# A change to a kernel

A Trainium2 kernel in raw Bass. Each change is traced through the code before it is run; then its result is given, and at the end why.

## The inputs

From the reference program:

~~~python
D_MODEL = 2048
BATCH = 1
SEQ = 128
DEPTH = 2
DEC_BATCH = 1
DEC_SEQ = 128
PAST_LEN = 128
GRID_W = 64
N_MIXERS = 2
NA_HEADS = 16
NA_HEAD_DIM = D_MODEL // NA_HEADS
NA_WIN_ROWS = 8
NA_WIN_COLS = 16
GLA_HEADS = 4
GLA_KEY_DIM = D_MODEL // 2
GLA_VAL_DIM = D_MODEL
GLA_DK = GLA_KEY_DIM // GLA_HEADS
GLA_DV = GLA_VAL_DIM // GLA_HEADS
GLA_GATE_RANK = 16
GLA_GATE_NORM = 16.0
GLA_CHUNK = 64
D_FF = 4 * D_MODEL
ROPE_THETA = 10000.0
EPS = 1e-6
ATTN_Q_BLOCK = 128
N_NA_LAYERS = (DEPTH + 1) // 2
N_GLA_LAYERS = DEPTH // 2
NEG_INF = -1e30
kernel_name = 'hybrid_natten_gla_diffusion_step'
_drawn_inputs = setup_inputs
def setup_inputs(seed: int = 0) -> dict:
    key = jax.random.key(seed)
    ks = jax.random.split(key, 24)
    nrm = lambda k, shape, s: jax.random.normal(k, shape, jnp.float32) * s
    d = D_MODEL
    return {
        'x_prompt': nrm(ks[0], (BATCH, SEQ, d), 1.0),
        'x_sample': nrm(ks[1], (DEC_BATCH, DEC_SEQ, d), 1.0),
        'cache_na_k': nrm(ks[2], (DEC_BATCH, N_NA_LAYERS, NA_HEADS, PAST_LEN, NA_HEAD_DIM), 1.0),
        'cache_na_v': nrm(ks[3], (DEC_BATCH, N_NA_LAYERS, NA_HEADS, PAST_LEN, NA_HEAD_DIM), 1.0),
        'state_gla': nrm(ks[4], (DEC_BATCH, N_GLA_LAYERS, 2, GLA_HEADS, GLA_DK, GLA_DV), 1.0),
        'c': nrm(ks[5], (DEC_BATCH, d), 1.0),
        'c_ctx': nrm(ks[6], (d,), 1.0),
        'w_ada': nrm(ks[7], (DEPTH, d, 6 * d), 0.5 * d ** -0.5),
        'b_ada': nrm(ks[8], (DEPTH, 6 * d), 0.01),
        'norm_g': 1.0 + nrm(ks[9], (DEPTH, 4, d), 0.01),
        'w_qkv_na': nrm(ks[10], (N_NA_LAYERS, d, 3 * d), d ** -0.5),
        'w_o_na': nrm(ks[11], (N_NA_LAYERS, d, d), d ** -0.5),
        'rpb_na': nrm(ks[12], (N_NA_LAYERS, NA_HEADS, 2 * NA_WIN_ROWS - 1, 2 * NA_WIN_COLS - 1), 0.1),
        'w_qkvg_gla': nrm(ks[13], (N_GLA_LAYERS, d, 2 * GLA_KEY_DIM + 2 * GLA_VAL_DIM), d ** -0.5),
        'w_a1_gla': nrm(ks[14], (N_GLA_LAYERS, 2, d, GLA_GATE_RANK), d ** -0.5),
        'w_a2_gla': nrm(ks[15], (N_GLA_LAYERS, 2, GLA_GATE_RANK, GLA_KEY_DIM), GLA_GATE_RANK ** -0.5),
        'b_a_gla': nrm(ks[16], (N_GLA_LAYERS, 2, GLA_KEY_DIM), 0.1),
        'g_head_gla': 1.0 + nrm(ks[17], (N_GLA_LAYERS, GLA_DV), 0.01),
        'w_o_gla': nrm(ks[18], (N_GLA_LAYERS, GLA_VAL_DIM, d), GLA_VAL_DIM ** -0.5),
        'w1_mlp': nrm(ks[19], (DEPTH, d, D_FF), d ** -0.5),
        'w2_mlp': nrm(ks[20], (DEPTH, D_FF, d), D_FF ** -0.5),
    }
def setup_inputs(seed=0):
    import zlib
    import numpy as np
    out = dict(_drawn_inputs(seed))
    spreads = {}
    factors = {'state_gla': 15.741,
     'norm_g': 3.66,
     'rpb_na': 4.019,
     'g_head_gla': 64.0,
     'cache_na_k': 8.0,
     'cache_na_v': 8.0}
    for name, (base, spread) in spreads.items():
        noise = np.random.default_rng([zlib.crc32(name.encode()), seed]).standard_normal(out[name].shape)
        drawn = base * np.exp(spread * noise) if base else spread * noise
        out[name] = __import__('jax').numpy.asarray(drawn.astype(out[name].dtype))
    for name, factor in factors.items():
        out[name] = (out[name] * factor).astype(out[name].dtype)
    return out
~~~

## The kernel

This version passes the check below. Parts that the changes do not touch are left out, as marked.

~~~python
import concourse.bass as bass
from concourse import mybir
from contextlib import ExitStack
import numpy as np
P = 128
D = 2048
KC = D // P
TOK = 128
T2 = 2 * TOK
FF = 4 * D
HID_GROUPS = FF // D
ADA = 6 * D
UNIT_ROWS = 1024
UKC = UNIT_ROWS // P
UC = 256
UNIT = UKC * UC
# ... lines 17 to 47 left out
    after = [s > t, s < t]
# ... lines 49 to 58 left out
def build_program(nc, x_prompt, x_sample, cache_na_k, cache_na_v, state_gla, c, c_ctx, w_ada, b_ada, norm_g,
# ... lines 60 to 70 left out
    with ctx:
# ... lines 72 to 85 left out
        RAW = sb("RAW", [P, 2, UNIT])
        WHI = sb("WHI", [P, 4, UNIT], f32r)
        WLO = sb("WLO", [P, 4, UNIT], f32r)
        ADW = sb("ADW", [P, 2, UNIT])
# ... lines 90 to 129 left out
        FIRST = [x.rearrange("p (c n) -> p c n", c=4) for x in (
            ADW[:, 0, :], ADW[:, 1, :], SCR[:, 2 * S4:2 * S4 + UNIT], SCR[:, 2 * S4 + UNIT:3 * S4])]
# ... lines 132 to 143 left out
        NB = D // UC // 2
# ... lines 145 to 147 left out
        PU = NB + 2
# ... lines 149 to 153 left out
        A_WO1 = A_QKV1 + 2 * NB
        A_MLP1 = A_WO1 + 3
        A_END = 2 * ADA // UC
        BETWEEN = {0: A_MLP0 - 1, 1: A_QKV1 - 1, 2: A_MLP1 - 1}
        QUAD_UNITS = [A_MLP0 + GU * g + PU for g in range(QUADS0)] + [A_MLP1 + SKIP, A_END - QU]
        assert A_MLP1 + SKIP + 2 * QU - 1 == A_END
        raw_in = [sem("raw_in0"), sem("raw_in1")]
        key_in = [sem("key_in0"), sem("key_in1")]
        hi_done = sem("hi_done")
        lo_done = sem("lo_done")
        unit0_used = sem("unit0_used")
        block_done = sem("block_done")
        bank_free = sem("bank_free")
        ada_in = [sem("ada_in0"), sem("ada_in1")]
        first_in = [sem(f"first_in{v}") for v in range(4)]
        first_out = sem("first_out")
        first_used, first_copied = sem("first_used"), sem("first_copied")
        first_sel, first_mod = sem("first_sel"), sem("first_mod")
        ada0_used = sem("ada0_used")
        ada_done = sem("ada_done")
        row_ready = sem("row_ready")
        row_out = sem("row_out")
        rows_in, rows_summed, rows_turned = sem("rows_in"), sem("rows_summed"), sem("rows_turned")
        mod_done = sem("mod_done")
        square_done = sem("square_done")
        hid_hi = sem("hid_hi")
        hid_done = sem("hid_done")
        h_ready = sem("h_ready")
        squared, crossed = sem("squared"), sem("crossed")
        SQUARES = [("x", -1, n, b) for n in range(4) for b in range(2)]
        for f in range(4):
            parts = ("y0", "x0", "y1", "x1", "y2", "x2", "g0", "g1", "x3", "g2")
            SQUARES += [(x, f, int(n), b) for x, n in parts for b in range(2) if x == "y" or f < 3]
            SQUARES += [(x, f, 3, b) for b in range(2) for x in "yg" if x == "y" or f < 3]
        SQUARED = {key: number + 1 for number, key in enumerate(SQUARES)}
        sumsq = sem("sumsq")
        std_ready = sem("std_ready")
        x_ready = sem("x_ready")
        xn_ready = sem("xn_ready")
        mod_x = sem("mod_x")
        mod_xs = sem("mod_xs")
        hm_hi = sem("hm_hi")
        y_zero = sem("y_zero")
        MAIN = psum[0:4]
        ROWB = psum[4]
        ROWS_TB = psum[5]
        YB = [psum[0:2], psum[6:8]]
        WIDE = [psum[0:2], psum[2:4]]
        GAIN_TB = psum[2]
        PROMPT_TB, SAMPLE_TB = [psum[4], psum[6]], [psum[5], psum[7], psum[2], psum[3]]
        BETWEEN_ROWB = psum[1]
        GAIN_ROW = WINM[0:2 * KC, :]
        GAINY = [x[:, 0:S4].rearrange("p (b n) -> p b n", b=2) for x in (TMP, TMP, SCR, TMP)]
        XJUNK = [x[:, S4 + 4 * YC:S4 + 6 * YC].rearrange("p (b n) -> p b n", b=2) for x in (TMP, TMP, SCR)]
        YG3 = [x[:, S4 + 6 * YC:S4 + 8 * YC].rearrange("p (b n) -> p b n", b=2) for x in (TMP, TMP, SCR, TMP)]
        YJUNK = [x[:, S4:S4 + 2 * YC].rearrange("p (b n) -> p b n", b=2) for x in (TMP, TMP, SCR, TMP)]
        gain_rows = nc.dram_tensor("gain_rows", [4, 2, D], f32, kind="Internal").ap()
        EVAC_INCS = (2, 2, 3, 1)
        gain_ready, gain_turned, gain_row = sem("gain_ready"), sem("gain_turned"), sem("gain_row")
        gain_stored, gain_in, y_gained = sem("gain_stored"), sem("gain_in"), sem("y_gained")
        diag_ready = sem("diag_ready")
        prompt_turned, sample_turned = sem("prompt_turned"), sem("sample_turned")
        prompt_xn, sample_xn = sem("prompt_xn"), sem("sample_xn")
        PLAN_WO0, PLAN_WO, PLAN_V = ((0, 1), (2, 3), (4, 5), ()), ((0,), (1,), (), ()), ((0, 1), (2, 3), (4, 5), (6, 7))
        PLAN_MLP = ((0,), (1,), (), ())
        def out_units(g, n, a):
            return () if a is None else tuple((g * PU + (a + NB + at), g * GU + (a + NB + at)) for at in PLAN_MLP[n])
        mod_rows = nc.dram_tensor("mod_rows", [2 * ADA // UC, 2, 2, 4, P], f32, kind="Internal").ap()
        FLUSHES = [(A_QKV0, 32, A_WO0, 0), (32, 40, 40, 0), (40, 64, 64 - 2 * QU, 2), (64, 80, A_WO1, QUADS0),
                   (80, 88, 88 - SKIP, QUADS0), (88, A_END, A_MLP1, QUADS0 + QUADS1)]
        FLUSH_AT = {(0, 0): 0, (0, 3): 1, (1, 0): 2, (2, 0): 3, (2, 3): 4, (3, 0): 5}
        ROWS = CB[:, 512:1024]
        ROWSUM_T = CB[:, 1024:1024 + P]
        QROW = CB[:, 1152:1152 + UC]
        PICK = [CB[:, 1408 + 32 * b:1440 + 32 * b] for b in range(2)]
        XF = X[:, :, :].rearrange("p b n -> p (b n)")
        QN = QU * UC
        QACC = [XF[:, QN * b:QN * b + QN] for b in range(2)]
        QH = QN
        QTILE = [XF[:, 2 * QN + QH * q:2 * QN + QH * q + QH] for q in range(2 * QN // QH)]
        x_park = nc.dram_tensor("x_park", [P, 2 * D], f32, kind="Internal").ap()
        quad_in = [sem(f"quad_in{q}") for q in range(2 * QN // QH)]
# ... lines 236 to 242 stand in the diff
        x_parked, x_back, pick_ready = sem("x_parked"), sem("x_back"), sem("pick_ready")
        NORM_OF = ((0, 0, 1, 2), (1, 0, 3, 5), (2, 1, 1, 2), (3, 1, 3, 5))
        def rows_stored(a):
            return a * 32 - A_QKV0 * 32
        def gained(f, b, n):
            return YG3[f][:, b, :] if n == YN - 1 else Y[:, b, YC * n:YC * n + YC]
        def norm_number(f, b, pre):
            return 4 * f + 2 * b + 1 + pre if f < 3 else 4 * f + b + 1
        def output_base(m):
            return m + 4 * NB * (HID_GROUPS - 1) + 2 * NB
        def evacuated(m0, n, b):
            return m0 * 2 + (4 + 2 * sum(EVAC_INCS[:n]) + EVAC_INCS[n] * (b + 1))
        FIRST_HEADS = 4 * FV
        ORDER = [(x, j) for j in range(NA_H // 2) for x in ("QK" if 2 * j < FIRST_HEADS else "QKV")]
        SLABS = len(ORDER)
        LAST = SLABS - 1
        TAIL = NA_H - 2
        SLAB_OF = {kind: r for r, kind in enumerate(ORDER)}
        HEAD_AT = {h + 2: h for h in range(TAIL)}
        PROBS_AT = {r + 1: h for r, h in HEAD_AT.items()}
        W = 2 * DH
        OQ = SCR[:, 0:S4].rearrange("p (h t) -> p h t", h=NA_H)
        O_HI = HIDF[:, S4:2 * S4].rearrange("p (c t) -> p c t", c=KC)
        O_LO = HIDF[:, 0:S4].rearrange("p (c t) -> p c t", c=KC)
        RING = SCR[:, 2 * S4:3 * S4]
        KR = [RING[:, 512 * j:512 * j + 512].rearrange("p (h t) -> p h t", h=2) for j in range(2)]
        VR = [RING[:, 1024 + 512 * j:1536 + 512 * j].rearrange("p (s n) -> p s n", s=2) for j in range(2)]
        FIRST_V = SCR[:, S4:S4 + 1024 * FV].rearrange("p (v s n) -> p v s n", v=FV, s=2)
        KCACHE = [RING[:, 2048 + DH * p:2048 + DH * p + DH] for p in range(2)]
        VCACHE = [RING[:, 2304 + DH * p:2304 + DH * p + DH] for p in range(2)]
        KCT = [RING[:, 2560 + P * p:2560 + P * p + P] for p in range(2)]
        NEWK = RING[:, 2816:2816 + W]
        PROB = [RING[:, 3072:3072 + 3 * P]] * (NA_H - 1) + [RING[:, 0:3 * P]]
        PROBT = [RING[:, 3456:3456 + 3 * P]] * (NA_H - 1) + [RING[:, 1024:1024 + 3 * P]]
        MAXES, NEGMAX, ROWSUM, RECIP = (
            [GS[:, 4 * x + 2 * p:4 * x + 2 * p + 2] for p in range(2)] for x in range(4))
        SCORE_B = [psum[5]] * (NA_H - 1) + [psum[4]]
        KEYS_B = [psum[6][:, 0:W]] * (NA_H - 1) + [psum[6][:, W:2 * W]]
        PROBT_B = [psum[6]] * (NA_H - 1) + [psum[7]]
        OUT_B = [psum[7][:, 0:T2]] * (NA_H - 1) + [psum[7][:, T2:2 * T2]]
        k_turned, o_done, o_copied = sem("k_turned"), sem("o_done"), sem("o_copied")
        kct_ready, newk_staged, newk_out = sem("kct_ready"), sem("newk_staged"), sem("newk_out")
        newv_out = [sem("newv_out0"), sem("newv_out1")]
        first_v_out = sem("first_v_out")
        scores_done, negmax_ready, exp_done = sem("scores_done"), sem("negmax_ready"), sem("exp_done")
        probs_ready, probs_turned, probt_ready = sem("probs_ready"), sem("probs_turned"), sem("probt_ready")
        kcache_in = [sem("kcache_in0"), sem("kcache_in1")]
        vcache_in = [sem("vcache_in0"), sem("vcache_in1")]
        def value_of(h):
            if h < FIRST_HEADS:
                return FIRST_V[:, h // 4, :, DH * (h % 4):DH * (h % 4) + DH]
            return VR[h // 2 % 2][:, :, DH * (h % 2):DH * (h % 2) + DH]
        def na_evacuated(kind, j):
            return 4 + 2 * (M_REST + SLAB_OF[kind, j] + 1)
        def attention_tensor(pe, unit, feature_body, token_body, ada_rows):
            mm, turn = nc.tensor.matmul, nc.tensor.transpose
            def keys(h):
                j, p = h // 2, h % 2
                pe.wait_ge(bank_free, na_evacuated("K", j))
                pe.wait_ge(kcache_in[p], 16 * (j + 1))
                if h:
                    pe.wait_ge(probt_ready, min(h, TAIL))
                    pe.wait_ge(newk_staged, min(h, TAIL))
                else:
                    pe.wait_ge(sem("bias_ready"), 1)
                    pe.wait_ge(sem("flip_in"), 16)
                if h == NA_H - 1:
                    pe.wait_ge(row_ready, A_WO0)
                turn(KEYS_B[h][:, 0:P], KCACHE[p], IDENT)
                return turn(KEYS_B[h][:, P:2 * P], KR[j % 2][:, p, 0:TOK], IDENT)
            def scores(h):
                j, p = h // 2, h % 2
                q, k = OQ[:, h, :], KR[j % 2][:, p, :]
                pe.wait_ge(exp_done, min(h, TAIL))
                s = SCORE_B[h]
                mm(s[:, 0:TOK], q[:, 0:TOK], k[:, 0:TOK], start=True, stop=True)
                mm(s[:, TOK:T2], q[:, TOK:T2], k[:, TOK:T2], start=True, stop=False)
                mm(s[:, TOK:T2], FLIP, BIAS[:, h, :], start=False, stop=True)
            def cache_scores(h):
                pe.wait_ge(kct_ready, h + 1)
# ... lines 323 to 381 left out
        def attention_scalar(act, split_hi, ada_row, store_row):
# ... lines 383 to 411 left out
            for r in range(SLABS):
# ... lines 413 to 423 left out
                split_hi(m, s, UNIT, (0,))
# ... lines 425 to 427 left out
                split_hi(m, s, UNIT, (1,))
# ... lines 429 to 434 left out
        def attention_vector(dve, split_lo, evacuate, halves):
# ... lines 436 to 466 left out
            for r in range(SLABS):
# ... lines 468 to 474 left out
                split_lo(m, s, UNIT, (0,))
# ... lines 476 to 482 left out
                split_lo(m, s, UNIT, (1,))
# ... lines 484 to 719 left out
        def gla_scalar(act, split_hi):
# ... lines 721 to 764 left out
            for r in range(R_QK, 3 * D // UC):
                n = r - R_ITEM
                i, t = n // 2, n % 2
                split_hi(M_QKV1 + r + 1, (r + 1) % 2, UNIT, range(2), r + 2 - R_QK if r + 1 < R_G else 0)
# ... lines 769 to 798 left out
        def gla_vector(dve, link, split_lo, evacuate):
# ... lines 800 to 888 left out
            for r in range(R_QK, 3 * D // UC):
                n = r - R_ITEM
                t = n % 2
                split_lo(M_QKV1 + r + 1, (r + 1) % 2)
# ... lines 893 to 985 left out
        def _(sp):
# ... lines 987 to 1061 left out
            def mlp_group(g, layer, m, a, at, more=False):
# ... lines 1063 to 1065 left out
                with sp.Fori(0, NB) as i:
                    for s in range(2):
                        load_slab(g * (4 * NB) + i * 2 + (m + s), w1_mlp[layer], 0, g * D + i * (2 * UC) + s * UC)
                        if s == 0:
                            unit_ada(i, 0)
                for n in range(YN):
                    plan = with_between(PLAN_MLP, n) if more else PLAN_MLP[n]
                    def ada(q):
                        if q < len(plan):
                            unit_ada(0, NB + plan[q])
                    load_out(g * (4 * NB) + (m + 2 * NB), n, w2_mlp[layer], g * D, range(4), ada)
# ... lines 1077 to 1093 left out
            with sp.Fori(len(GATE_INCS), NB) as i:
# ... lines 1095 to 1107 left out
        def _(pe):
# ... lines 1109 to 1372 left out
            def mlp_group(g, layer, m, a, f, norm=None, quads=None):
                with pe.Fori(0, NB) as i:
                    for s in range(2):
                        slab = g * (4 * NB) + i * 2 + (m + s)
                        ada = g * PU + i + a if s == 0 and a is not None else None
                        step(slab, s, features_out(HM), ada, filled(f), modulated(2 * layer + 1))
                def between(n, x):
                    planned_ada(None if a is None else g * PU + (a + NB), PLAN_MLP)(n, x)
                    if quads is not None and n == YN - 1 and x == 2:
                        quad_rows(g + quads)
                for n in range(YN):
                    out_slab(g * (4 * NB) + (m + 2 * NB), n, FULL(HID),
# ... lines 1385 to 1413 left out
        def _(act):
            actv = nc.scalar.activation
            def split_hi(m, s, n=UNIT, units=range(2), keys=0):
# ... lines 1417 to 1496 left out
            def out_slab(m0, n, ada=(), f=None, last=False, keys=0):
# ... lines 1498 to 1511 left out
                if not last:
                    split_hi(m + 2, 0, UNIT, range(2), keys)
# ... lines 1514 to 1592 left out
            def first_hi(q):
                m = M_QKV0 + q // 2
                split_hi(m, m % 2, UNIT, (q % 2,))
# ... lines 1596 to 1622 left out
            def mlp_group(g, layer, m, a, complete=False, last=False):
                with act.Fori(0, NB) as i:
                    for s in range(2):
                        slab = g * (4 * NB) + i * 2 + (m + s)
                        ada = (g * PU + i + a, g * GU + i + a) if s == 0 and a is not None else None
                        step(slab, s, ada, (g * KC + i * 4 + (layer * HID_GROUPS * KC + 2 * s), i, s))
                m0 = g * (4 * NB) + (m + 2 * NB)
                f = 2 * layer + 1 if complete else None
                for n in range(YN):
                    out_slab(m0, n, out_units(g, n, a), f, last and n == YN - 1)
                if complete:
                    finish_stage(m0, f, 1, 0)
            mlp(0, M_MLP0, A_MLP0, QUADS0, 0)
            for n in range(YN):
                out_slab(M_QKV1, n, tuple((A_QKV1 + at, A_QKV1 + SKIP + at) for at in PLAN_V[n]), None, False, 1 if n == YN - 1 else 0)
            gla_scalar(act, split_hi)
            for n in range(YN):
                out_slab(M_WO1, n, tuple((A_WO1 + at, A_WO1 + SKIP + at) for at in PLAN_WO[n]), 2)
            finish_stage(M_WO1, 2, 1, 3)
            mlp(1, M_MLP1, None, QUADS1, QUADS0)
        @block.vector
        def _(dve):
            tt = nc.vector.tensor_tensor
            ts = nc.vector.tensor_scalar
            own = sem("dve_own")
            count = [0]
            def link(ins):
                count[0] += 1
                ins.then_inc(own, 1)
                dve.wait_ge(own, count[0])
            dve.sem_inc(lo_done, 2 + 2 * M_QKV0)
            dve.sem_inc(bank_free, 2 * M_REST)
            dve.sem_inc(hid_done, 2)
            dve.sem_inc(quad_step, 1)
            def split_lo(m, s, n=UNIT, units=range(2)):
                for u in units:
                    dve.wait_ge(hi_done, m * 2 + u + 1)
                    tt(WLO[:, 2 * s + u, 0:n], RAW[:, u, 0:n], WHI[:, 2 * s + u, 0:n].bitcast(f32),
                       ALU.subtract).then_inc(lo_done, 1)
            def sum_rows(i):
                rows = 4 * (FLUSHES[i][1] - FLUSHES[i][0])
                dve.wait_ge(rows_in, 16 * (i + 1))
                nc.vector.reduce_sum(ROWSUM_T[0:rows, :], ROWS[0:rows, :].rearrange("p (j n) -> p n j", j=4),
                                     AX.X).then_inc(rows_summed, 1)
            def add_biases(i):
                first, end = 2 * FLUSHES[i][0], 2 * FLUSHES[i][1]
                dve.wait_ge(rows_turned, i + 1)
                tt(MODT[:, first:end, :], ROWS_TB[:, 0:2 * (end - first)].rearrange("p (k b) -> p k b", b=2),
                   BT[:, first:end].unsqueeze(2).broadcast_to([P, end - first, 2]), ALU.add).then_inc(mod_done, 1)
                dve.wait_ge(mod_done, i + 1)
            def evacuate(m, s, how):
                for b in range(2):
                    dve.wait_ge(block_done, m * 2 + b + 5)
                    how(MAIN[2 * s + b], b).then_inc(bank_free, 1)
            def halves(dst, bank):
                return nc.vector.reduce_sum(dst, bank.rearrange("p (h t) -> p t h", h=2), AX.X)
            def to_blocks(dst, first):
                return lambda i, s: lambda bank, b: halves(
                    dst[:, ds(i * 4 + (first + 2 * s + b), 1), :].rearrange("p o t -> p (o t)"), bank)
            def to_tokens(dst, col):
                return lambda i, s: lambda bank, b: ts(
                    dst[:, b, ds(i * (2 * UC) + (col + s * UC), UC)], bank[:, 0:UC], 1.0, None, ALU.mult)
            def store_gain(f):
                dve.wait_ge(gain_turned, f + 1)
                ts(GAIN_ROW, GAIN_TB[0:2 * KC, 0:P], 1.0, None, ALU.mult).then_inc(gain_row, 1)
            def gain_y(f, n, b):
                y = Y[:, b, YC * n:YC * n + YC]
                dve.wait_ge(gain_in, 32 * (f + 1))
                if n < YN - 1:
                    dve.wait_ge(squared, SQUARED["y", f, n, b])
                tt(gained(f, b, n), y, GAINY[f][:, b, YC * n:YC * n + YC], ALU.mult).then_inc(y_gained, 1)
            def cross(f, n, b):
                at = 8 * f + 2 * n + b + 1
                dve.wait_ge(y_gained, at)
                if f == 1:
                    dve.wait_ge(x_back, 16)
                if n:
                    dve.wait_ge(crossed, at - 2)
                nc.vector.scalar_tensor_tensor(XJUNK[f][:, b, :], gained(f, b, n), 1.0, X[:, b, YC * n:YC * n + YC], ALU.mult,
                                               ALU.mult, accum_out=ACC[:, XG, b, n:n + 1]).then_inc(crossed, 1)
            def quad_tile(q, k, slot, at):
                dve.wait_ge(quad_zero, q * 2 + 2)
                dve.wait_ge(quad_in[slot], q * (32 * PER_SLOT[slot]) + (at * 32 + 32))
                dve.wait_ge(quad_step, q * KC + (k + 1))
                for b in range(2):
                    scale = CS[:, ds(k, 1), b:b + 1].rearrange("p o n -> p (o n)")
                    end = nc.vector.scalar_tensor_tensor(QACC[b], QTILE[slot], scale, QACC[b], ALU.mult, ALU.add)
# ... lines 1710 to 1723 stand in the diff
                if flush is not None:
                    sum_rows(flush)
                if f is not None:
                    if n >= 2:
                        for x in (range(2) if n == 2 else (2,)):
                            for b in range(2):
                                gain_y(f, x, b)
                    if n == 3 and f < 3:
                        for x in range(3):
                            for b in range(2):
# ... lines 1734 to 1747 stand in the diff
                if add:
                    end = tt(y, bank, y, ALU.add)
                else:
                    end = ts(y, bank, 1.0, None, ALU.mult)
                end.then_inc(bank_free, EVAC_INCS[n])
            def rstd(r, dst, std=STD):
                dve.wait_ge(std_ready, r + 1)
                link(nc.vector.reciprocal(dst, std))
            def diag(b):
                ts(DIAG[:, b, :], IDENT, XR[:, b:b + 1], None, ALU.mult).then_inc(diag_ready, 1)
            def gain(layer, norm, mod, plus):
                first = ADA_BLOCKS * layer + KC * mod
                ng = NGT[:, (4 * layer + norm) * KC:(4 * layer + norm + 1) * KC]
                link(ts(GAIN[:, :, :], MODT[:, first:first + KC, :], plus, None, ALU.add))
                link(tt(GAIN[:, :, :], GAIN[:, :, :],
                        ng.unsqueeze(2).broadcast_to([P, KC, 2]), ALU.mult))
            def gain_post(f, layer, norm, mod):
                gain(layer, norm, mod, 0.0)
                dve.sem_inc(gain_ready, 1)
            def residual(f, n, b):
                dve.wait_ge(y_gained, 8 * f + 2 * n + b + 1)
                if f == 3:
                    dve.wait_ge(x_back, 32)
                x = X[:, b, YC * n:YC * n + YC]
                nc.vector.scalar_tensor_tensor(x, gained(f, b, n), YR[:, b:b + 1], x, ALU.mult, ALU.add).then_inc(
                    x_ready, 1)
            def stream_norm(m0, f, b, add):
                n = YN - 1
                evacuate_out(m0 + 2 * n, n, b, add, Y, YB, (5, 8)[b])
                dve.wait_ge(bank_free, evacuated(m0, n, b))
                gain_y(f, n, b)
                s = slice(b, b + 1)
                if f == 3:
                    dve.wait_ge(squared, SQUARED["y", f, n, b])
                    nc.vector.reduce_sum(SUMS[:, YY, s], ACC[:, YY, b], AX.X).then_inc(sumsq, 1)
                    rstd(norm_number(f, b, 0), YR[:, s], STD[:, s])
                    return
                cross(f, n, b)
                dve.wait_ge(squared, SQUARED["g", f, n, b])
                dve.wait_ge(crossed, 8 * f + 7 + b)
                nc.vector.reduce_sum(SUMS[:, :, b], ACC[:, :, b], AX.X).then_inc(sumsq, 1)
                dve.wait_ge(sumsq, norm_number(f, b, 0) + 1)
                link(ts(TWICE[:, s], SUMS[:, XG, s], 2.0, None, ALU.mult))
                rstd(norm_number(f, b, 0), YR[:, s], STD[:, s])
                stt = nc.vector.scalar_tensor_tensor
                link(stt(SUM1[:, s], SUMS[:, GG2, s], YR[:, s], TWICE[:, s], ALU.mult, ALU.add))
                link(stt(SUM2[:, s], SUM1[:, s], YR[:, s], SUMS[:, XX, s], ALU.mult, ALU.add))
                ts(XSUM[:, s], SUM2[:, s], 0.0, None, ALU.max).then_inc(sumsq, 1)
                residual(f, 0, b)
                rstd(norm_number(f, b, 1), XR[:, s], STD[:, s])
                diag(b)
            def both_norms(f, m0, add, layer, norm, mod):
                flush = FLUSH_AT.get((f, YN - 1))
                stream_norm(m0, f, 0, add)
                if flush is not None:
                    add_biases(flush)
                gain(layer, norm, mod, 1.0)
                dve.sem_inc(sem("pre_gain"), 1)
                residual(f, 1, 0)
                split_lo(m0 + 2 * YN, 0, UNIT, (0,))
                residual(f, 2, 0)
                residual(f, 3, 0)
                split_lo(m0 + 2 * YN, 0, UNIT, (1,))
                stream_norm(m0, f, 1, add)
                residual(f, 1, 1)
                shift = ADA_BLOCKS * layer + KC * (mod - 1)
                for g in range(4):
                    if g + 2 < YN:
                        residual(f, g + 2, 1)
                    dve.wait_ge(sample_turned, 4 * (f + 1) + g + 1)
                    bank = SAMPLE_TB[g]
                    for k in range(4 * g, 4 * g + 4):
                        at = P * (k % 4)
                        end = ts(SQ[:, k, TOK:T2], bank[:, at:at + P], GAIN[:, k, 1:2], MODT[:, shift + k, 1:2],
                                 ALU.mult, ALU.add)
                    end.then_inc(mod_xs, 1)
                    if g == 1:
                        modulated_lo(f + 1, 0)
                        modulated_lo(f + 1, 1)
                modulated_lo(f + 1, 2)
# ... lines 1828 to 1864 left out
            def first_lo(q):
                m = M_QKV0 + q // 2
                split_lo(m, m % 2, UNIT, (q % 2,))
# ... lines 1868 to 1885 left out
            split_lo(M_REST, M_REST % 2, UNIT, (0,))
            dve.wait_ge(block_done, 4 + 2 * M_QKV0 + first_last + 1)
            first_values(0)
            split_lo(M_REST, M_REST % 2, UNIT, (1,))
# ... lines 1890 to 1893 left out
            attention_vector(dve, split_lo, evacuate, halves)
# ... lines 1895 to 1909 left out
            def mlp_group(g, layer, m, complete=False, quad=None):
                with dve.Fori(0, NB) as i:
                    hidden_body(g, i, layer, m, quad)
                for n in range(YN):
                    out_slab(g * (4 * NB) + (m + 2 * NB), n, True, 2 * layer + 1 if complete else None,
                             complete and layer and n == YN - 1, quad=quad)
            def hidden_body(g, i, layer, m, quad):
                for s in range(2):
                    slab = g * (4 * NB) + i * 2 + (m + s)
                    k = g * KC + i * 4 + (layer * HID_GROUPS * KC + 2 * s)
                    hid = [HID[:, ds(i * 4 + (2 * s + b), 1), :].rearrange("p o t -> p (o t)") for b in range(2)]
                    split_lo(slab + 1, 1 - s)
                    if quad is not None and s == 0:
                        quad_tile(quad, i, 0, i)
# ... lines 1924 to 1942 left out
            gla_vector(dve, link, split_lo, evacuate)
# ... lines 1944 to 1955 left out
        def _(pool):
# ... lines 1957 to 1990 left out
            def quad(q):
# ... lines 1992 to 2023 left out
            for q in range(QUADS0):
                quad(q)
# ... lines 2026 to 2035 left out
            for q in range(QUADS0, QUADS0 + QUADS1):
                quad(q)
# ... lines 2038 to 2063 left out
~~~

## The check

Each version is built for the chip and then run in the instruction-level simulator with its race detector on. The run must end, and the outputs must be finite and agree with the reference within bounds. A version can fail by a data race, a semaphore race, a deadlock, NaN or inf, wrong values, a read of memory that it has not written, or a refusal by the build. The simulator fills memory that was never written with NaN and refuses most reads of bytes that still belong to an earlier tile.

## Change 1, to the kernel above

~~~diff
--- before.py
+++ after.py
@@ -236,7 +236,7 @@
         quad_step, quad_summed = sem("quad_step"), sem("quad_summed")
         quad_row, quad_out = sem("quad_row"), sem("quad_out")
         quad_zero = sem("quad_zero")
-        UP_TILES = NB
+        UP_TILES, OUT_TILES = NB, 3
         QUAD_SLOT = [0 if k < UP_TILES else (k - UP_TILES + 1) % 2 for k in range(KC)]
         QUAD_BEFORE = [max((p for p in range(k) if QUAD_SLOT[p] == QUAD_SLOT[k]), default=None) for k in range(KC)]
         PER_SLOT = [QUAD_SLOT.count(s) for s in range(2)]
@@ -1710,14 +1710,12 @@
                 end.then_inc(quad_step, 1)
             def quad_out_tile(q, n, x):
                 if q is not None:
-                    k = UP_TILES + 3 * n + x
+                    k = UP_TILES + OUT_TILES * n + x
                     quad_tile(q, k, QUAD_SLOT[k], QUAD_SLOT[:k].count(QUAD_SLOT[k]))
             def out_slab(m0, n, add, f=None, last=False, dst=Y, banks=YB, quad=None):
                 m = m0 + 2 * n
-                split_lo(m + 1, 1, UNIT, (0,))
+                split_lo(m + 1, 1)
                 quad_out_tile(quad, n, 0)
-                split_lo(m + 1, 1, UNIT, (1,))
-                quad_out_tile(quad, n, 1)
                 flush = FLUSH_AT.get((f, n))
                 if n == 1 and f is not None:
                     store_gain(f)
@@ -1734,14 +1732,14 @@
                                 cross(f, x, b)
                     if n == YN - 1:
                         return
-                split_lo(m + 2, 0, UNIT, (0,))
-                quad_out_tile(quad, n, 2)
-                split_lo(m + 2, 0, UNIT, (1,))
+                split_lo(m + 2, 0)
+                quad_out_tile(quad, n, 1)
                 if flush is not None:
                     add_biases(flush)
                     gain_post(*NORM_OF[f])
                 for b in range(2):
                     evacuate_out(m, n, b, add, dst, banks, b + 7)
+                quad_out_tile(quad, n, 2)
             def evacuate_out(m, n, b, add, dst, banks, ends):
                 bank, y = banks[n % 2][b][:, :], dst[:, b, YC * n:YC * n + YC]
                 dve.wait_ge(block_done, m * 2 + ends)
~~~

### Trace

1. Hunks in order.
 - Constants: `OUT_TILES = 3` is added beside `UP_TILES = NB`.
 - `quad_out_tile`: `3 * n` becomes `OUT_TILES * n`.
 - Start of `out_slab`: both units of `split_lo(m + 1, 1)` now come first, then tile 0. Tile 1 leaves this spot. It touches WLO, `hi_done`, `lo_done`, QACC, QTILE and `quad_step`.
 - End of `out_slab`: both units of `split_lo(m + 2, 0)`, then tile 1, then the flush work, then both `evacuate_out` calls, then tile 2. It touches the Y banks, `block_done`, `bank_free` and `quad_step`.

2. Numbers. `KC = 2048 // 128 = 16` and `NB = 2048 // 256 // 2 = 4`. The up phase runs k = 0..3. Out tiles are k = 4 + 3n + x: n=0 gives 4, 5, 6; n=1 gives 7, 8, 9; n=2 gives 10, 11, 12; n=3 gives 13, 14, 15. The name `OUT_TILES` changes no value. Slots are `(k - 3) % 2` from k = 4: 1, 0, 1, 0, and k = 15 uses slot 0. The order of k on VectorE is unchanged, so `QUAD_SLOT[:k].count(...)` still names the right load.

3. Does the merged split break WLO? `split_lo` waits `hi_done` at `m * 2 + u + 1` for u = 0, then 1, and writes `WLO[:, 2 * s + u, 0:n]`. The sequence of splits, with its waits and increments, is the same. Only tiles have moved between them. That closes at `dve.wait_ge(hi_done, m * 2 + u + 1)`.

4. Does the early `return` now drop a tile? It is under `if f is not None` and `n == YN - 1`. Before, tile 2 (k = 15) was already behind it. Now tile 1 (k = 14) is as well. A group with a quad and a non-None f would already lack step 15, and the next `quad_tile` would wait on `q * KC + (k + 1)` short by one. The quad therefore has to lie in groups with f None. The driver calls are left out, but the complete count of 16 in the passing kernel requires this, so the skip is not a new loss.

5. Do adjacent accumulations on QACC race? `quad_tile` waits `quad_step` at `q * KC + (k + 1)`, and the initial `dve.sem_inc(quad_step, 1)` makes that the completion of tile k - 1. For q = 0, k = 5 waits for 6, met after k = 4 ends. The b = 0 operation precedes b = 1, whose completion increments. VectorE is strict FIFO, and the semaphore covers the read after write the Trainium skill's VectorE page warns about. No race appears here.

6. Who needs tile 15? TensorE has, in `mlp_group`, `if quads is not None and n == YN - 1 and x == 2:` followed by `quad_rows(g + quads)`. This sums the finished accumulators over partitions, so it needs all 16 tiles. For q = 0 that is `quad_step` at 17 with the initial one. The body of `quad_rows` is left out, so its wait value is inferred from the data it uses.

7. Where does that call lie against the last output blocks? The hook is named `between`, and an output column slab has four weight units (`load_out(..., range(4), ada)`). Four units have three gaps, x = 0, 1, 2. So x == 2 is the last gap, ahead of the fourth unit's matmuls. The body of TensorE's `out_slab` is left out, but the name and the counts agree with this.

8. Middle trip, n = 1: VectorE runs tile 7, both splits of m + 2, tile 8, evacuates at `block_done` m*2 + 7 and m*2 + 8, then runs tile 9. TensorE calls no `quad_rows` at n = 1, so it finishes the blocks. The late tile costs time only.

9. Last trip, n = 3, q = 0. VectorE runs tiles 13 and 14, leaving `quad_step` at 16. It then enters `evacuate_out(m, n, 0, ..., 7)` and `evacuate_out(m, n, 1, ..., 8)`, with `dve.wait_ge(block_done, m * 2 + ends)`. Value m*2 + 8 is the slab's last block and comes from the fourth unit. TensorE stands in front of that unit inside `quad_rows(0)`, waiting for 17. Step 17 comes only from `quad_out_tile(quad, n, 2)`, now after both evacuations. TensorE waits for VectorE and VectorE waits for TensorE.

10. Can the old placement avoid this? There tile 15 followed `split_lo(m + 2, 0)`, whose weight slots need only slab m's units consumed, ahead of the last gap. So the accumulator could finish before x == 2. Only the new position ties it to the last block.

11. Could another queue supply the missing step? Printed increments of `quad_step` are the initial one and `end.then_inc(quad_step, 1)`. Pool's quad code supplies loads and zeros, which does not complete the VectorE sum.

12. Weighing: operands, slots, tile order and splits hold. The fault is tile 15 moved behind the evacuation while `quad_rows` sits ahead of the last block. The cycle is met on every schedule if the hook lies where its name and counts place it. The doubt rests on the omitted bodies. The forecast is a deadlock in the first group that carries a quad.

Verdict before the run: it deadlocks (chance of passing: 20 in 100).

### Result

The version deadlocked.

~~~text
DeadlockException: Deadlock detected!
simulate(): machine quiescent with 8 timeline(s) still parked — deadlock:
  Core 0: DVE waits for PE, PE waits for DVE.
  The program has branches, so an instruction said to be still to come may never run.
  Core 0: DVE is stuck at I-14050 (TensorTensor, kernel.py:1747): block_done (Sem107) is 102 and must be >= 103. PE I-4652 (Matmult, kernel.py:1157) adds 1 on each pass of its loop, and PE is stuck in that loop at I-5241; 160 more instructions would add to it.
  Core 0: PE is stuck at I-5241 (RegisterAlu, just before kernel.py:1185): quad_step (Sem155) is 16 and must be >= 17. DVE I-13687 (TensorScalarPtr, kernel.py:1709) adds 1 on each pass of its loop, and DVE is stuck in that loop at I-14050; 25 more instructions would add to it.
  Core 0: SP is stuck at I-16489 (FusedRegOps, just before kernel.py:991): lo_done (Sem105) is 104 and must be >= 105. DVE I-13658 (TensorTensor, kernel.py:1660) adds 1 on each pass of its loop, and DVE is stuck in that loop at I-14050; 161 more instructions would add to it.
  Core 0: PL is stuck at I-16090 (Memset, kernel.py:1993): quad_summed (Sem156) is 0 and must be >= 1. PE I-5250 (Matmult, kernel.py:1185) would add 1, but comes 8 instructions after I-5241, where PE is stuck; 1 more instruction would add to it.
  Core 0: ACT is stuck at I-16611 (FusedRegOps, just before kernel.py:1439): quad_summed (Sem156) is 0 and must be >= 1. PE I-5250 (Matmult, kernel
~~~

## Trying a fix

Step 9 found it: VectorE's `block_done`, 102 against 103, is the first evacuation at n=3; TensorE's `quad_step`, 16 against 17, is tile 15 behind it. The repair must run tile 15 before both evacuations on that slab only; n=0 to 2 have no `quad_rows`.

~~~diff
--- before.py
+++ after.py
@@ -1735,4 +1735,6 @@
                 split_lo(m + 2, 0)
                 quad_out_tile(quad, n, 1)
+                if n == YN - 1:
+                    quad_out_tile(quad, n, 2)
                 if flush is not None:
                     add_biases(flush)
@@ -1740,5 +1742,6 @@
                 for b in range(2):
                     evacuate_out(m, n, b, add, dst, banks, b + 7)
-                quad_out_tile(quad, n, 2)
+                if n < YN - 1:
+                    quad_out_tile(quad, n, 2)
             def evacuate_out(m, n, b, add, dst, banks, ends):
                 bank, y = banks[n % 2][b][:, :], dst[:, b, YC * n:YC * n + YC]
~~~

Tile 15 now raises `quad_step` to 17 before VectorE waits for the last blocks, so `quad_rows` can finish and TensorE can reach the fourth unit. Every group still runs 16 tiles in order. The new risk is tile 15 directly behind tile 14, but its `quad_step` wait covers QACC and its load likely needs only tile 13's slot. A later hidden fault remains possible, though the pass is expected. Chance of passing: 90 in 100.

The patched version passed the check.

The pass confirms that tile 15 ahead of both waits on `block_done` ends the cycle; the patched version was not run on a chip. It cures the fault and gives up the late tile at n=3. "Every group still runs 16 tiles" holds only for groups that carry a quad. "On that slab only" is where the move is needed, not a limit. The remark on tile 15's load guessed at left-out lines.

## Why change 1 failed

The deciding rule comes from the code and the message: a producer must not stand behind a wait that its consumer's queue can satisfy only after consuming. Before the change, tile 15 ran between the two unit splits of m + 2, ahead of both evacuations. The Trainium skill's page on debugging hangs names unsatisfiable semaphore waits as a cause of hangs, so a chip would hang too (not run).

The trace in hindsight. Step 9 decided it and reached the real pair.

Step 10 is false in a detail: "There tile 15 followed `split_lo(m + 2, 0)`". In the kernel before the change it followed only `split_lo(m + 2, 0, UNIT, (0,))` and preceded the split of unit 1. Its conclusion stands.

Step 9 ties only m*2 + 8 to the fourth unit. The message stops VectorE already at m*2 + 7, the b = 0 wait, so neither count that the two evacuations need had arrived.

Steps 6 and 7 rested on the omitted bodies of `quad_rows` and TensorE's `out_slab`; the message settles both the wait for 17 and the hook ahead of the blocks. Step 11's view of Pool's loads was a guess, and step 4's placement of the quads was inferred.

To carry over. When work that raises a semaphore is moved behind a wait on another engine, find every wait for the count that this work raises and check, at the last trip as well, that the wait now in front of the work does not depend, directly or through other engines, on an instruction behind one of them.
